# A change to a kernel

A Trainium2 kernel in raw Bass. Each change is traced through the code before it is run; then its result is given, and at the end why.

## The inputs

From the reference program:

~~~python
D_MODEL = 1024
BATCH = 1
SEQ = 512
DEPTH = 2
EPS_RMS = 1e-6
EPS_LN = 1e-5
W_CONV = D_MODEL
CONV_K = 31
W_POOL = D_MODEL
POOL_WINDOWS = (2, 4, 8, 16)
POOL_GROUPS = len(POOL_WINDOWS)
POOL_GW = W_POOL // POOL_GROUPS
W_EVEN_IN = 3 * W_CONV + 2 * W_POOL
W_EVEN_MIX = W_CONV + W_POOL
LRU_HEADS = 12
LRU_HD = 128
W_LRU = LRU_HEADS * LRU_HD
LRU_CONV_K = 4
LRU_C = 8.0
N_EVEN = (DEPTH + 1) // 2
N_ODD = DEPTH // 2
N_A_LAYERS = DEPTH // 2
N_B_LAYERS = DEPTH - N_A_LAYERS
SSM_GROUP = 16
SSM_GROUPS = D_MODEL // SSM_GROUP
SSM_STATE = 64
SSM_CHUNK = 128
DT_MIN = 1e-3
DT_MAX = 1e-1
HEAD_DIM = 64
N_HEADS = D_MODEL // HEAD_DIM
N_KV_HEADS = N_HEADS // 4
GQA_GROUP = N_HEADS // N_KV_HEADS
WINDOW = 128
ATTN_BLOCK = 128
ROPE_THETA = 500000.0
ROT_DIM = HEAD_DIM // 4
D_FF = 4 * D_MODEL
PLE_DIM = 256
RMS_EPS = 1e-6
NEG_INF = -1e30
_drawn_inputs = setup_inputs
def setup_inputs(seed=0):
    out = dict(first_inputs(seed))
    for name, value in second_inputs(seed + 1).items():
        if name != "x":
            out[name + "_2"] = value
    return out
def setup_inputs(seed=0):
    import zlib
    import numpy as np
    out = dict(_drawn_inputs(seed))
    spreads = {}
    factors = {'norm_even': 4.147,
     'conv_a_b': 8.0,
     'ln_a_g': 8.0,
     'ln_a_b': 8.0,
     'pool_b': 8.0,
     'norm_odd': 6.184,
     'b_rg': 8.0,
     'b_ig': 8.0,
     'norm_mix_2': 6.611,
     'ssm_lambda_re_2': 64.0,
     'ssm_log_dt_2': 2.714,
     'ssm_b_re_2': 3.684,
     'ssm_b_im_2': 3.704,
     'ssm_c_re_2': 3.753,
     'ssm_c_im_2': 3.718,
     'kv_norm_2': 8.0,
     'attn_sinks_2': 24.665,
     'norm_ple_2': 8.0,
     'norm_final_2': 7.99}
    for name, (base, spread) in spreads.items():
        noise = np.random.default_rng([zlib.crc32(name.encode()), seed]).standard_normal(out[name].shape)
        drawn = base * np.exp(spread * noise) if base else spread * noise
        out[name] = __import__('jax').numpy.asarray(drawn.astype(out[name].dtype))
    for name, factor in factors.items():
        out[name] = (out[name] * factor).astype(out[name].dtype)
    return out
~~~

## The kernel

This version passes the check below. Parts that the changes do not touch are left out, as marked.

~~~python
import itertools
import math
from collections import deque
from contextlib import ExitStack
import numpy as np
import concourse.bass as bass
from concourse import mybir
F32 = mybir.dt.float32
F32R = mybir.dt.float32r
ALU = mybir.AluOpType
ACT = mybir.ActivationFunctionType
AX = mybir.AxisListType
T = 512
# ... lines 14 to 84 left out
    def inc(self, name, key, by=1):
        s = self.sem(name)
        self.count[name] += by
        assert (name, key) not in self.value, (name, key)
        self.value[name, key] = self.count[name]
        return s, by
    def at(self, name, key):
        s = self.sem(name)
        assert self.known is None or (name, key) in self.known, (name, key)
        return s, self.known[name, key] if self.known else 1
class Banks:
    def __init__(self, aps):
        self.queue, self.bank = deque((ap, None) for ap in aps), {}
    def take(self, key, freed_by):
        ap, before = self.queue.popleft()
        self.queue.append((ap, freed_by if isinstance(freed_by, tuple) else (freed_by, key)))
        self.bank[key] = ap
        return ap, before
    def add(self, ap, before):
        self.queue.append((ap, before))
def program(nc, ctx, known, D):
    m = Signals(nc, ctx, known)
    inc, at = m.inc, m.at
    def sb(name, shape, dt=F32, c=ctx):
        return c.enter_context(nc.sbuf_tensor(name, shape, dt))
    H = sb("H", [128, 8, T])
# ... lines 111 to 116 left out
    MEAN = sb("MEAN", [128, 128])
# ... lines 118 to 120 left out
    SM = sb("SM", [128, 16])
# ... lines 122 to 130 left out
    ACC = sb("ACC", [128, T])
# ... lines 132 to 136 left out
    banks = Banks(psum[:6])
# ... lines 138 to 180 left out
    PJ = sb("PJ", [128, 8, T], F32, scope)
# ... lines 182 to 184 left out
    RK = sb("RK", [128, 4], F32, scope)
# ... lines 186 to 203 left out
    def vec(name, c):
        return VE[:, VCOL[name] + c:VCOL[name] + c + 1]
    def tmp(i):
        return TMP[:, i, 0:T]
# ... lines 208 to 222 left out
    def high(act, i):
# ... lines 224 to 226 left out
        act.activation(WH[:, i % NS, :], RAW[:, i % NR, :], ACT.Copy).then_inc(*inc("w_hi", i))
# ... lines 228 to 237 left out
    def linear(pe, what, xh, xl, chunks, freed_by, ready=None, between={}, first=False):
        i = IDX[what]
        wh, wl = weights(i)
        b, before = banks.take(what, freed_by)
        if before:
            pe.wait_ge(*at(*before))
        pe.wait_ge(*at("w_hi" if first or not ready else "w_lo", i))
# ... lines 245 to 278 left out
    def square(act, k, c, src, fast=False):
# ... lines 280 to 283 left out
        elif not (fast and c % 2) and c - 2 >= step:
            act.wait_ge(*at("acc", (k, c - 2)))
        act.activation(dst, src, ACT.Square).then_inc(*inc("sq", (k, c)))
    def add_square(pool, k, c, fast=False):
# ... lines 288 to 290 left out
        pool.wait_ge(*at("sq", (k, c)))
        if c > step:
            pool.wait_ge(*at("acc", (k, c - step)))
        pool.tensor_tensor(ACC[:, :], ACC[:, :], tmp(c % 2), ALU.add).then_inc(*inc("acc", (k, c)))
    def add_square2(dve, k, c):
        dve.wait_ge(*at("sq", (k, c)))
        if c > 3:
            dve.wait_ge(*at("acc2", (k, c - 2)))
        dve.tensor_tensor(acc2(k), acc2(k), tmp(1), ALU.add).then_inc(*inc("acc2", (k, c)))
    def stat_sums(pe, k, fast=False, pool=banks):
        b, before = pool.take(("sums", k), "stat_ms")
        if before:
            pe.wait_ge(*at(*before))
        pe.wait_ge(*at("acc", (k, 6 if fast else 7)))
        if fast:
            pe.wait_ge(*at("acc2", (k, 7)))
        sums = [ACC[:, :], acc2(k)] if fast else [ACC[:, :]]
# ... lines 308 to 311 left out
        last.then_inc(*inc("stat_sums", k))
    def stat_mean(dve, k, eps=1e-6):
        dve.wait_ge(*at("stat_sums", k))
        dve.tensor_scalar(SM[:, 4:8], banks.bank["sums", k][:, 0:4], eps, None, ALU.add).then_inc(
            *inc("stat_ms", ("sums", k)))
    def stat_root(pool, k):
        pool.wait_ge(*at("stat_ms", ("sums", k)))
        pool.tensor_tensor(SM[:, 8:12], SM[:, 4:8], SM[:, 0:4], ALU.pow).then_inc(*inc("stat_root", k))
    def stat_spread(pe, k, pool=banks):
        b, before = pool.take(("spread", k), "ln_n" if k == "ln" else "rs")
        if before:
            pe.wait_ge(*at(*before))
        pe.wait_ge(*at("stat_root", k))
# ... lines 325 to 328 left out
    def rs(k):
        return RS[:, NORMS.index(k) % 2, :]
    def stat_copy(act, k):
        act.wait_ge(*at("stat_spread", k))
        act.activation(rs(k), banks.bank["spread", k][:, :], ACT.Copy).then_inc(*inc("rs", ("spread", k)))
    def scaled(dve, out, what, k):
        dve.wait_ge(*at("unit", what))
        dve.wait_ge(*at("rs", ("spread", k)))
        return dve.tensor_tensor(out, banks.bank[what][:, :], rs(k), ALU.mult)
    def split_hi(act, k, c, dst, src, scale=1.0):
        act.activation(dst, src, ACT.Copy, scale=scale).then_inc(*inc("x_hi", (k, c)))
# ... lines 340 to 345 left out
    def add_to_h(dve, what, n, key, before=None):
# ... lines 347 to 349 left out
        dve.tensor_tensor(H[:, n, :], H[:, n, :], banks.bank[what][:, :], ALU.add).then_inc(*inc("h", key))
    def even_what(n):
        return EVEN_UNIT[EVEN[n][0]](EVEN[n][1])
    def sp_start(sp):
        sp.dma_start(VE[:, 0:8], D["vecs"][:, 0:8]).then_inc(*inc("ld_norm", 0, 16))
        for c in range(8):
            sp.dma_start(H[:, c, :], D["xT"][c]).then_inc(*inc(f"ld_h{c}", c, 16))
# ... lines 357 to 367 left out
        for _ in range(12):
# ... lines 369 to 398 left out
    def ln_mean(pe):
        b, before = banks.take("mean", "ln_sub")
        pe.wait_ge(*at(*before))
        pe.wait_ge(*at("conv_sum", 7))
        pe.matmul(b[:, :], MEAN[:, :], LS[:, :], start=True, stop=True).then_inc(*inc("ln_mean", 0))
# ... lines 404 to 406 left out
    def act_even(act):
# ... lines 408 to 420 left out
        act.activation(SP4[:, 0, :], SP4[:, 0, :], ACT.Exp, scale=-1.0).then_inc(*inc("sp4_a", 1))
# ... lines 422 to 437 left out
    def conv_first(act, p):
        for c in (2 * p, 2 * p + 1):
            act.wait_ge(*at("evac_d", ("in_even", 0, c)))
# ... lines 441 to 443 left out
            act.activation(CB[c % 2][:, :], UP[:, c, 0:T], ACT.Identity, bias=vec("conv_a_b", c),
                           scale=w).then_inc(*inc("conv0", c))
    def act_even_follow(act, n, s):
        kind, c = EVEN[n]
        what = even_what(n)
        if kind == "G" and s == 0:
            act.wait_ge(*at("evac_d", what))
            act.activation(tmp(2 + c % 2), tmp(2 + c % 2), ACT.Tanh, scale=0.5).then_inc(*inc("glu_tanh", c))
# ... lines 452 to 454 left out
        elif kind == "S" and s == 0:
            act.wait_ge(*at("evac_d", what))
            act.activation(E1hf[:, c, :], E1hf[:, c, :], ACT.Silu).then_inc(*inc("b_silu", c))
        elif kind == "P" and s == 1:
            for o in range(4 * c, 4 * c + 4):
                act.wait_ge(*at("evac_d", ("yb", o)))
                split_hi(act, "yb", o, E1h[:, o, :], E1lf[:, o, :], vec("pool_scale", o))
        elif kind == "F" and s == 0:
            act.wait_ge(*at("evac_d", what))
# ... lines 464 to 474 left out
    def act_ln(act, n):
        for i in range(9):
            if i < 8:
                act.wait_ge(*at("ln_n", i if i < 7 else ("spread", "ln")))
                if i > 1:
                    act.wait_ge(*at("x_lo", ("ya", i - 2)))
                act.activation(CB[i % 2][:, :], chunk(i), ACT.Silu, bias=vec("ln_a_b", i),
                               scale=vec("ln_a_g", i)).then_inc(*inc("ln_silu", i))
# ... lines 483 to 500 left out
    def dve_even(dve):
# ... lines 502 to 505 left out
        dve.memset(SM[:, 0:4], -0.5).then_inc(*inc("const_d", 0))
# ... lines 507 to 531 left out
    def dve_even_follow(dve, n, s, parameters):
        kind, c = EVEN[n]
        what = even_what(n)
        if kind == "G" and s == 0:
            if c > 1:
                dve.wait_ge(*at("evac_d", ("in_even", 0, c - 2)))
            scaled(dve, tmp(2 + c % 2), what, "even").then_inc(*inc("evac_d", what))
        elif kind == "A" and s == 0:
            dve.wait_ge(*at("unit", what))
            dve.wait_ge(*at("glu_sig", c))
            dve.tensor_tensor(chunk(c), banks.bank[what][:, :], tmp(2 + c % 2), ALU.mult).then_inc(*inc("evac_d", what))
        elif kind == "B" and s == 0:
# ... lines 544 to 547 left out
            scaled(dve, TMP[:, 4 + c % 2, 16:16 + T], what, "even").then_inc(*inc("evac_d", what))
# ... lines 549 to 553 left out
        elif kind == "S" and s == 0:
            scaled(dve, E1hf[:, c, :], what, "even").then_inc(*inc("evac_d", what))
        elif kind == "P" and s == 0:
            for o in range(4 * c, 4 * c + 4):
                dve.wait_ge(*at("unit", what if o % 4 == 3 else ("yb", o)))
                dve.wait_ge(*at("b_silu", o))
                dve.scalar_tensor_tensor(E1lf[:, o, :], banks.bank["yb", o][:, :], vec("pool_b", o), E1hf[:, o, :],
                                         ALU.add, ALU.mult).then_inc(*inc("evac_d", ("yb", o)))
# ... lines 562 to 564 left out
        elif kind == "F" and s == 0:
            scaled(dve, AG[:, c, :], what, "even").then_inc(*inc("evac_d", what))
        elif kind == "K" and s == 0:
# ... lines 568 to 576 left out
            elif c == 4:
                stat_mean(dve, "ln", 1e-5)
                dve.wait_ge(*at("stat_spread", "ln"))
                for i in range(10):
                    if i < 8:
                        dve.tensor_tensor(chunk(i), chunk(i), banks.bank["spread", "ln"][:, :], ALU.mult).then_inc(
# ... lines 583 to 636 left out
    def pool_even_follow(pool, n, s):
        kind, c = EVEN[n]
        what = even_what(n)
        if kind == "G" and s == 0:
# ... lines 641 to 644 left out
            pool.wait_ge(*at("rs", ("spread", "even")))
            pool.tensor_tensor(t, t, rs("even"), ALU.mult).then_inc(*inc("glu_sig", c))
        elif kind == "B" and s == 0:
            g = c // 2
            src = 4 + c % 2
            pool.wait_ge(*at("evac_d", what))
# ... lines 651 to 674 left out
    rbanks.bank = banks.bank
    def pe_odd(pe):
        for _ in range(2):
# ... lines 678 to 743 left out
    def act_odd(act):
        for n in range(len(ODD) + 3):
# ... lines 746 to 775 left out
            if kind == "R":
                for h in pair(c, 0) + pair(c, 1):
                    act.wait_ge(*at("evac_a", ("r", h)))
                    if h > 3:
                        act.wait_ge(*at("scan", h - 4))
                    act.activation(lru_t(h), GT[:, h % 4, :], ACT.Tanh, scale=SP4[:, 0, h:h + 1]).then_inc(*inc("lru_tanh", h))
# ... lines 782 to 787 left out
    def act_first(act, n):
        kind, c = ODD[n]
        if kind == "X":
            if c == 1:
                stat_copy(act, "odd")
            for h in xs_of(c):
                act.wait_ge(*at("xp", h))
                w = VE[:, VCOL["conv_c_w"] + 4 * h:VCOL["conv_c_w"] + 4 * h + 1]
                act.activation(own_bank("X", h), XP[:, h % 2, 0:T], ACT.Identity, bias=vec("conv_c_b", h),
                               scale=w).then_inc(*inc("xc0", h))
# ... lines 798 to 804 left out
    def act_gates(act, heads):
        for h in heads:
# ... lines 807 to 809 left out
            act.activation(GT[:, h % 4, :], banks.bank["r", h][:, :], ACT.Sigmoid,
                           bias=vec("b_rg", h)).then_inc(*inc("evac_a", ("r", h)))
# ... lines 812 to 814 left out
            act.activation(IX[:, h % 8, :], banks.bank["i", h][:, :], ACT.Sigmoid,
                           bias=vec("b_ig", h)).then_inc(*inc("evac_a", ("i", h)))
    def act_last(act, n, s):
# ... lines 818 to 825 left out
        elif kind == "Q" and s == 0:
            for i in (2 * c, 2 * c + 1):
# ... lines 828 to 830 left out
                act.activation(sq_buf(i), H[:, i, :], ACT.Square).then_inc(*inc("sq", ("final", i)))
# ... lines 832 to 835 left out
    def lru_exp(act, h):
# ... lines 837 to 840 left out
        act.activation(lru_e(h), GT[:, h % 4, :], ACT.Exp, scale=SP4[:, 1, h:h + 1]).then_inc(*inc("lru_exp", h))
# ... lines 842 to 892 left out
    def dve_last(dve, n, s):
        kind, c = ODD[n]
        what = odd_what(n)
# ... lines 896 to 903 left out
        elif kind == "Q" and s == 0:
            for i in (2 * c, 2 * c + 1):
                dve.wait_ge(*at("unit", what if i % 2 else ("q4", i)))
                dve.wait_ge(*at("h", ("out_odd", 0, i)))
                dve.tensor_tensor(H[:, i, :], H[:, i, :], banks.bank["q4", i][:, :], ALU.add).then_inc(*inc("h", ("q4", i)))
# ... lines 909 to 956 left out
    def act_params(act, part):
# ... lines 958 to 960 left out
        elif part == 1:
            act.wait_ge(*at("par", "lre_dt"))
            act.activation(FT[:, 1, :], sw(1), ACT.Exp, scale=4.0).then_inc(*inc("par_a", "decay"))
# ... lines 964 to 1023 left out
        for _ in range(10):
# ... lines 1025 to 1063 left out
        tt(sw(4), sw(4), sw(0), ALU.mult, name="coef")
# ... lines 1065 to 1098 left out
    def act_iota(act):
        act.wait_ge(*at("scan", 10))
        act.activation(CB[0][:, 0:128], CO[:, CC["iota"]:CC["iota"] + 128], ACT.Copy).then_inc(*inc("iota", 0))
    def act_turns(act, q):
# ... lines 1103 to 1106 left out
        act.activation(y, y, ACT.Sin, bias=SM2[:, 24:25], scale=-2 * PI).then_inc(*inc("cos", (q, 1)))
        act.activation(x, x, ACT.Sin, scale=-2 * PI).then_inc(*inc("sin", q))
# ... lines 1109 to 1123 left out
    def act_b(act):
        act.wait_ge(*at("bx_zero", 0))
        act.wait_ge(*at("bb", 1))
        for r in range(2):
            for par in range(2):
                ps = slice(64 * par, 64 * par + 64)
                act.activation(BX[ps, r, :, 16 * par:16 * par + 16], BB[ps, r, :, :], ACT.Copy,
                               scale=-1.0 if r else 1.0).then_inc(*(inc("bx", 0) if r and par else inc("bx_part", (r, par))))
# ... lines 1132 to 1179 left out
    def act_pad(act, kind, q):
# ... lines 1181 to 1186 left out
        for r in range(2):
            act.wait_ge(*at(f"{kind}_sum", (q, r)))
            for par in range(2):
# ... lines 1190 to 1194 left out
                act.activation(o, job_buf(kind, q)[2 * r][ps], ACT.Copy).then_inc(
# ... lines 1196 to 1198 left out
    def pe_square_sums(pe, chunks):
        for c in chunks:
            if c == 0:
                _, before = banks.take(("sums", "final"), "stat_ms")
                pe.wait_ge(*at(*before))
            b = banks.bank["sums", "final"]
            pe.wait_ge(*at("sq", ("final", c)))
# ... lines 1206 to 1208 left out
            last.then_inc(*(inc("stat_sums", "final") if c == 7 else inc("sq_mm", c)))
    def pe_norms(pe):
        b, before = banks.take(("spread", "mix"), "ssm_mix")
        pe.wait_ge(*at(*before))
        pe.wait_ge(*at("stat_root", "final"))
# ... lines 1214 to 1216 left out
        b, before = banks.take(("spread", "final"), "rs")
# ... lines 1218 to 1221 left out
    def dve_norms(dve):
        b = banks.bank["sums", "final"]
        dve.wait_ge(*at("stat_sums", "final"))
        dve.tensor_scalar(SM2[:, 8:12], b[:, 0:8:2], 1e-6, None, ALU.add).then_inc(*inc("first_ms", 0))
        dve.wait_ge(*at("first_ms", 0))
        dve.scalar_tensor_tensor(SM2[:, 12:16], SM2[:, 8:12], 1e-6, b[:, 1:8:2], ALU.mult, ALU.add).then_inc(
            *inc("stat_ms", ("sums", "final")))
    def pool_norms(pool):
        pool.wait_ge(*at("stat_ms", ("sums", "final")))
        pool.tensor_tensor(SM2[:, 16:24], SM2[:, 8:16], SM2[:, 0:8], ALU.pow).then_inc(*inc("stat_root", "final"))
    def u_buf(q):
        u = tmp(q % 2) if q else banks.bank["u0"][:, :]
# ... lines 1234 to 1236 left out
    def dve_u(dve, q):
# ... lines 1238 to 1240 left out
        elif q == 1:
            dve.wait_ge(*at("rs", ("spread", "mix")))
        dve.scalar_tensor_tensor(u_buf(q).rearrange("p j c -> p c j"), steps(H[:, q, :]), G12[:, q:q + 1],
                                 steps(banks.bank["spread", "mix"][:, :]), ALU.mult, ALU.mult).then_inc(
            *(inc("ssm_mix", ("spread", "mix")) if q == 1 else inc("ssm_u", q)))
    def u_part(q):
        return tmp(8) if q % 2 else ACC[:, :]
    def pool_u(pool, q):
        pool.wait_ge(*at("rs", ("spread", "mix")))
        if q > 3:
            pool.wait_ge(*at("u_made", q - 2))
        pool.tensor_tensor(u_part(q), H[:, q, :], rs("mix"), ALU.mult).then_inc(*inc("u_part", q))
    def act_u(act, q):
# ... lines 1254 to 1256 left out
        act.activation(u_buf(q).rearrange("p j c -> p c j"), steps(u_part(q)), ACT.Copy, scale=G12[:, q:q + 1]).then_inc(
# ... lines 1258 to 1265 left out
    def act_u4(act):
        act.wait_ge(*at("ssm_u", 0))
        for j in range(4):
            for pr in (1, 3):
                o, x = copy_u4(j, pr)
                act.activation(o, x, ACT.Copy).then_inc(*(inc("u4_a", 0) if (j, pr) == (3, 3) else inc("u4_a", (j, pr))))
    def sp_u(sp, q):
        sp.wait_ge(*(at("u_made", q) if q > 1 else at("ssm_mix", ("spread", "mix"))))
# ... lines 1274 to 1301 left out
    def pe_transposes(pe, q):
        pe.wait_ge(*at("px", q))
        for r in range(2):
            b, before = banks.take(("mt", q, r), "mt")
# ... lines 1306 to 1309 left out
    def act_transposes(act, q):
        if q > 1:
            act.wait_ge(*at("v_mm", (q - 2, 1)))
        for r in range(2):
            act.wait_ge(*at("px_t", (q, r)))
            act.activation(MT[:, q % 2, r, :, :].rearrange("p a b -> p (a b)"), banks.bank["mt", q, r][:, :],
                           ACT.Copy).then_inc(*inc("mt", ("mt", q, r)))
    def pe_toeplitz(pe, q):
        z = q % 3
        b, before = banks.take(("tt", q), "tt_copy")
# ... lines 1320 to 1334 left out
    def act_toeplitz(act, q):
# ... lines 1336 to 1341 left out
        for j in range(4):
            act.activation(TT[32 * j:32 * j + 32, z, :, 32 * j:128], bv[:, :, 0:128 - 32 * j], ACT.Copy).then_inc(
                *inc("tt_copy", ("tt", q) if j == 3 else (q, j)))
    def pe_v(pe, q):
        for r in range(2):
            b, before = vbanks.take(("v", q, r), "state")
# ... lines 1348 to 1357 left out
    def act_decay(act, q):
# ... lines 1359 to 1363 left out
        act.activation(z, FT[:, 1, 4 * q:4 * q + 4].unsqueeze(2).to_broadcast([128, 4, 128]), ACT.Copy).then_inc(
            *inc("decay_all", q))
        act.wait_ge(*at("decay_all", q))
        act.activation(z[:, :, 0:1], z[:, :, 0:1], ACT.Copy, scale=0.0).then_inc(*inc("decay", q))
    def dve_turn_in(dve, q):
        c, s = (t[:, q, :, :].rearrange("p g c -> p (g c)") for t in (COS, SIN))
        vr, vi = (banks.bank["v", q, r][:, :] for r in range(2))
        t0, t1 = tmp(2), tmp(3)
# ... lines 1372 to 1411 left out
    def pe_y(pe, q):
        z = q % 3
        b, before = ybanks.take(("y", q), "gelu")
# ... lines 1415 to 1437 left out
    vbanks.bank = ybanks.bank = banks.bank
    def pe_ssm(pe):
        for _ in range(4):
# ... lines 1441 to 1445 left out
        b, before = banks.take("u0", "u4_d")
# ... lines 1447 to 1527 left out
    def pe_glu_start(pe, chunks):
        for what in GLU[:3]:
            i = IDX[what]
            wh, wl = weights(i)
            if chunks[0] == 0:
                _, before = banks.take(what, "evac_a" if what[2] > 7 else "evac_d")
# ... lines 1534 to 1536 left out
            for c in chunks:
                pe.wait_ge(*at("g_lo7" if c == 7 else "g_lo", ("g", c)))
                ws = slice(128 * c, 128 * c + 128)
# ... lines 1540 to 1542 left out
    def pe_glu(pe):
        pe_glu_start(pe, range(7, 8))
        for what in GLU[3:]:
            linear(pe, what, P0h, P0l, range(8), "evac_a" if what[2] > 7 else "evac_d")
    def act_glu(act):
        for n in range(9):
            if n < 8:
# ... lines 1550 to 1554 left out
                act.activation(tmp(2 + n % 2), banks.bank[gate][:, :], ACT.Sigmoid).then_inc(*inc("evac_a", gate))
                highs(act, IDX[gate] + 5)
            if n > 0:
                norm_in_act(act, "mlp0", n - 1, [("mlp0", P1h, vec("norm_mlp", n - 1))], ("glu", n - 1))
    def dve_glu(dve):
        for n in range(9):
            if n < 8:
                value = ("glu", 0, n)
                s = tmp(2 + n % 2)
                if n == 0:
                    dve.wait_ge(*at("rs", ("spread", "final")))
                    dve.wait_ge(*at("u_part", 7))
                dve.scalar_tensor_tensor(H[:, n, :], H[:, n, :], vec("final_norm", n), rs("final"), ALU.mult,
                                         ALU.mult).then_inc(*inc("h", ("final", n)))
                dve.wait_ge(*at("unit", value))
                dve.wait_ge(*at("evac_a", ("glu", 0, 8 + n)))
                dve.tensor_tensor(s, s, banks.bank[value][:, :], ALU.mult).then_inc(*inc("evac_d", value))
                dve.wait_ge(*at("evac_d", value))
                dve.wait_ge(*at("h", ("final", n)))
                h = H[:, n, :].rearrange("p (c i) -> p c i", i=4)
                dve.tensor_tensor(h, h, s.rearrange("p (i c) -> p c i", i=4), ALU.add).then_inc(*inc("h", ("glu", n)))
            if n > 0:
                split_lo_scaled(dve, "mlp0", n - 1, P1l[:, n - 1, :], H[:, n - 1, :], vec("norm_mlp", n - 1),
# ... lines 1578 to 1585 left out
    def p_buf(l, kc):
        return PB[:, kc, :] if l else tmp(4 + kc)
# ... lines 1588 to 1596 left out
    def pe_proj(pe, l, h, pool=banks):
        what = (f"proj{l}", 0, h)
# ... lines 1599 to 1601 left out
        for n in range(4):
            c = 4 * h + n
            b, before = pool.take(("pj", l, c), "evac_a")
            pe.wait_ge(*at(*before))
            for kc in range(2):
                if h == 0 and n == 0:
                    pe.wait_ge(*at("x_lo", (("p", l), kc)))
                ws = slice((n * 2 + kc) * 128, (n * 2 + kc) * 128 + 128)
# ... lines 1610 to 1614 left out
                if kc == 1:
                    last.then_inc(*inc("unit", what if n == 3 else ("pj", l, c)))
                yield
    def act_proj(act, l, chunks):
        for c in chunks:
            h, n = c // 4, c % 4
            act.wait_ge(*at("unit", (f"proj{l}", 0, h) if n == 3 else ("pj", l, c)))
            act.activation(PJ[:, c, :], banks.bank["pj", l, c][:, :], ACT.Copy).then_inc(*inc("evac_a", ("pj", l, c)))
# ... lines 1623 to 1628 left out
    def mlp_tmp(q, c):
        return tmp(2 + c % 4)
    def pe_mlp(pe, l):
        k = f"mlp{l}"
        for part, q in MLP:
            for c in range(8):
                what = (f"{part}{l}", 0, 8 * q + c) if part == "up" else (f"down{l}", q, c)
                if part == "up":
                    linear(pe, what, *mlp_norm(l), range(8), "evac_d", k if (q, c) == (0, 0) else None)
                else:
                    linear(pe, what, *mlp_split(l, q), range(8), "h", (f"hidden{l}", q) if c == 0 else None)
                if (part, q, c) == ("up", 0, 0):
                    stat_sums(pe, k)
                elif (part, q, c) == ("up", 0, 1):
                    stat_spread(pe, k)
    def act_mlp(act, l):
        k = f"mlp{l}"
        for part, q in MLP:
            for c in range(8):
                what = (f"{part}{l}", 0, 8 * q + c) if part == "up" else (f"down{l}", q, c)
                highs(act, IDX[what] + 4)
                if part == "up":
                    if (q, c) == (0, 0):
                        continue
# ... lines 1653 to 1656 left out
                elif q == 3:
                    norm_in_act(act, f"ple{l}", c, [(f"ple{l}", mlp_norm(l)[0], vec("norm_ple", 8 * l + c))], what)
    def act_hidden(act, l, q, c):
        s = mlp_tmp(q, c)
        act.wait_ge(*at("evac_d", (f"up{l}", 0, 8 * q + c)))
        act.activation(mlp_split(l, q)[0][:, c, :], s, ACT.Square)
        act.activation(s, s, ACT.Square).then_inc(*inc("x_hi", ((f"hidden{l}", q), c)))
    def dve_hidden(dve, l, q, c):
        what = (f"up{l}", 0, 8 * q + c)
        dve.wait_ge(*at("unit", what))
        dve.wait_ge(*at("rs", ("spread", f"mlp{l}")))
        dve.scalar_tensor_tensor(mlp_tmp(q, c), banks.bank[what][:, :], 0.0, rs(f"mlp{l}"), ALU.max,
                                 ALU.mult).then_inc(*inc("evac_d", what))
# ... lines 1670 to 1672 left out
    def dve_mlp(dve, l):
        for part, q in MLP:
            for c in range(9):
                if part == "up":
                    if (q, c) == (0, 0):
                        stat_mean(dve, f"mlp{l}")
                        continue
# ... lines 1680 to 1685 left out
                else:
# ... lines 1687 to 1689 left out
                    if q == 3 and c > 0:
                        xh, xl = mlp_norm(l)
                        split_lo_scaled(dve, f"ple{l}", c - 1, xl[:, c - 1, :], H[:, c - 1, :],
                                        vec("norm_ple", 8 * l + c - 1), xh[:, c - 1, :])
    def pool_mlp(pool, l):
        for part, q in MLP:
            for c in range(8):
                what = (f"{part}{l}", 0, 8 * q + c) if part == "up" else (f"down{l}", q, c)
                lows(pool, IDX[what] + 4)
                if (part, q, c) == ("up", 0, 0):
                    stat_root(pool, f"mlp{l}")
                elif part == "down" and q == 3:
                    add_square(pool, f"ple{l}", c)
    def pe_ple(pe, l):
        for n in range(8):
            linear(pe, (f"gate{l}", 0, n), *mlp_norm(l), range(8), ("h", ("ple", l, n)), f"ple{l}" if n == 0 else None)
            if n == 0:
                stat_sums(pe, f"ple{l}")
            elif n == 1:
                stat_spread(pe, f"ple{l}")
    def ple_outs(n):
        return [("kv", P2h, vec("kv_norm", n)), ("att", P0h, vec("norm_mix", 8 + n))]
    def ple_bank(l, c):
        return banks.bank[f"gate{l}", 0, c][:, :]
    def act_ple(act):
        for n in range(8):
            if n == 0:
                highs(act, IDX[("gate0", 0, n)] + 4)
                continue
            if n == 1:
                stat_copy(act, "ple0")
                act_ple_gate(act, 0, 0)
            act_ple_gate(act, 0, n)
            highs(act, IDX[("gate0", 0, n)] + 4)
            for c in [0, 1] if n == 1 else [n]:
                norm_in_act(act, "att", c, ple_outs(c), ("ple", 0, c))
    def act_last_ple(act):
        for n in range(8):
            if n == 0:
                highs(act, IDX[("gate1", 0, n)] + 4)
                continue
# ... lines 1731 to 1736 stand in the diff
                act_last_chunk(act, c)
    def act_last_chunk(act, c):
# ... lines 1739 to 1744 stand in the diff
    def dve_ple_sum(dve, l, c):
        s = ple_bank(l, c)
        dve.wait_ge(*at("ple_sig", (l, c)))
        dve.wait_ge(*at("evac_a", ("pj", l, c)))
        dve.tensor_tensor(s, s, PJ[:, c, :], ALU.mult).then_inc(*inc("ple_y", (l, c)))
        dve.wait_ge(*at("ple_y", (l, c)))
        dve.wait_ge(*at("h", (f"down{l}", 3, c)))
        dve.tensor_tensor(H[:, c, :], H[:, c, :], s, ALU.add).then_inc(*inc("h", ("ple", l, c)))
    def dve_kv(dve, c):
        split_lo_scaled(dve, "kv", c, P2l[:, c, :], H[:, c, :], vec("kv_norm", c), P2h[:, c, :])
    def dve_q_in(dve, chunks):
        for c in chunks:
            split_lo_scaled(dve, "att", c, P0l[:, c, :], H[:, c, :], vec("norm_mix", 8 + c), P0h[:, c, :])
    def dve_ple(dve):
        stat_mean(dve, "ple0")
        for c in range(8):
            if c != 1:
                scaled(dve, ple_bank(0, c), ("gate0", 0, c), "ple0").then_inc(*inc("evac_d", ("gate0", 0, c)))
            if c == 0:
                scaled(dve, ple_bank(0, 1), ("gate0", 0, 1), "ple0").then_inc(*inc("evac_d", ("gate0", 0, 1)))
            if c > 1:
                dve_kv(dve, c - 1)
            dve_ple_sum(dve, 0, c)
            if c == 1:
                dve_kv(dve, 0)
            if c in (2, 3, 4):
                dve_q_in(dve, [c - 2])
        dve_kv(dve, 7)
# ... lines 1773 to 1778 stand in the diff
                scaled(dve, ple_bank(1, 1), ("gate1", 0, 1), "ple1").then_inc(*inc("evac_d", ("gate1", 0, 1)))
            dve_ple_sum(dve, 1, c)
    def pool_ple(pool, l):
        for n in range(9):
            if n < 8:
                lows(pool, IDX[(f"gate{l}", 0, n)] + 4)
                if n == 0:
                    stat_root(pool, f"ple{l}")
            if l == 0 and n < 8:
                add_square(pool, "att", n)
            elif l and n < 7:
                add_square(pool, "out", n)
    def rope_bufs(key):
        kind, n = key
        if kind == "k":
            return tmp(2 * n), tmp(2 * n + 1)
        return RP[:, 2 * (n % 2), :], RP[:, 2 * (n % 2) + 1, :]
    def rope_what(key):
        return ("wk" if key[0] == "k" else "wq", 0, key[1])
    def rope_out(key):
        return KT[:, key[1], :] if key[0] == "k" else Q[:, key[1], :]
    def dve_rope_in(dve, key):
        what = rope_what(key)
        if key[0] == "q" and key[1] < 2:
            dve.wait_ge(*at("unit", ("wv", 0, 1)))
        elif key[0] == "q":
            dve.wait_ge(*at("rope", ("q", key[1] - 2)))
        scaled(dve, rope_bufs(key)[0], what, "att").then_inc(*inc("evac_d", what))
    def pe_rope(pe, key):
        b, before = banks.take(("rot", key), "rope_m")
        pe.wait_ge(*at(*before))
        pe.wait_ge(*at("evac_d", rope_what(key)))
# ... lines 1811 to 1826 left out
    def pe_values(pe, hf):
        what = ("wv", 0, hf)
        wh, wl = weights(IDX[what])
        pe.wait_ge(*at("w_lo", IDX[what]))
        for tb in range(4):
            if hf == 0:
                _, before = banks.take(("v", tb), "evac_a")
                pe.wait_ge(*at(*before))
            o = banks.bank["v", tb][:, 0:256]
            for kc in range(4):
                c = 4 * hf + kc
                ts, ws = slice(128 * tb, 128 * tb + 128), slice(256 * kc, 256 * kc + 256)
# ... lines 1839 to 1845 left out
    def act_values(act):
        act.wait_ge(*at("v_root", 0))
        for tb in range(4):
            act.wait_ge(*at("unit", ("v", tb) if tb < 3 else ("wv", 0, 1)))
            act.activation(V[:, tb, :], banks.bank["v", tb][:, 0:256], ACT.Copy,
                           scale=RK[:, tb:tb + 1]).then_inc(*inc("evac_a", ("v", tb)))
    def place(n):
        kv, blk = n // 4, n % 4
        return kv, blk, (128 if blk == 0 else 0), (128 if blk == 0 else 256), slice(64 * (kv % 2), 64 * (kv % 2) + 64)
    def pe_scores(pe, n):
        kv, blk, k0, nk, p_ = place(n)
        ks = slice(128 * blk - 128 + k0, 128 * blk + 128)
        for hp in range(2):
            b, before = banks.take(("s", n, hp), "att_s")
# ... lines 1860 to 1866 left out
    def s_buf(n, hp):
        return tmp(2 * (n % 2) + hp)
# ... lines 1869 to 1916 left out
    def wt_buf(n, hf):
        return tmp(4 + 2 * (n % 2) + hf)
    def pe_weights(pe, n):
        for hf in halves(n):
            b, before = banks.take(("wt", n, hf), "evac_a")
# ... lines 1922 to 1928 left out
    def act_weights(act, n):
        for hf in halves(n):
# ... lines 1931 to 1933 left out
            act.activation(wt_buf(n, hf), banks.bank["wt", n, hf][:, :], ACT.Copy).then_inc(*inc("evac_a", ("wt", n, hf)))
    def pe_out(pe, n):
        kv, blk, k0, nk, p_ = place(n)
        b, before = banks.take(("o", n), "x_lo")
        pe.wait_ge(*at(*before))
        if n == 0:
            pe.wait_ge(*at("evac_a", ("v", 3)))
        for i, hf in enumerate(halves(n)):
            pe.wait_ge(*at("evac_a", ("wt", n, hf)))
# ... lines 1943 to 1945 left out
    def out_parts(n):
        kv, blk, k0, nk, p_ = place(n)
        cs, ts = slice(4 * (kv // 2), 4 * (kv // 2) + 4), slice(128 * blk, 128 * blk + 128)
# ... lines 1949 to 1956 left out
    def pe_att(pe):
        linear(pe, ("wk", 0, 0), P2h, P2l, range(8), "evac_d", "kv")
        stat_sums(pe, "att")
        linear(pe, ("wk", 0, 1), P2h, P2l, range(8), "evac_d")
# ... lines 1961 to 1965 left out
        for n in range(4):
            linear(pe, ("wq", 0, n), P0h, P0l, range(8), "evac_d")
            if n:
                pe_rope(pe, ("q", n - 1))
        linear(pe, ("wq", 0, 4), P0h, P0l, range(8), "evac_d", between={3: lambda: pe_rope(pe, ("q", 3))})
        for _ in range(2):
            fbanks.queue.append(banks.queue.popleft())
        products = pe_fill(pe)
        def fill(n, after):
            for _ in range(FILL.get(n, (4, 8))[after]):
# ... lines 1976 to 1989 left out
        for j in range(4):
            for _ in pe_wo(pe, "wob", j, banks):
                pass
    fbanks = Banks([])
    fbanks.bank = banks.bank
# ... lines 1995 to 2001 left out
    def pe_queries(pe, n):
        what = ("wq", 0, n)
        wh, wl = weights(IDX[what])
        b, before = fbanks.take(what, "evac_d")
        pe.wait_ge(*at(*before))
        pe.wait_ge(*at("w_hi", IDX[what]))
        for c in range(8):
            ws = slice(128 * c, 128 * c + 128)
# ... lines 2010 to 2019 left out
    def wo_unit(part, n):
        return (part, 0, n // 2) if n % 2 else (part, "half", n // 2)
    def wo_sum(part, n):
        return ("wo", 0, n) if part == "wob" else (part, n)
    def pe_wo(pe, part, j, pool):
        what = (part, 0, j)
        wh, wl = weights(IDX[what])
        first = 4 if part == "wob" else 0
        pe.wait_ge(*at("w_lo", IDX[what]))
        if j == 0:
            pe.wait_ge(*at("x_lo", ("o", 15 if first else 7)))
        for m in range(2):
            n = 2 * j + m
            b, before = pool.take((part, n), ("h", wo_sum(part, n)))
            pe.wait_ge(*at(*before))
            for kc in range(4):
                ws = slice((4 * m + kc) * 128, (4 * m + kc) * 128 + 128)
                pe.matmul(b[:, :], wh[:, ws], P1h[:, first + kc, :], start=kc == 0, stop=False)
                yield
                pe.matmul(b[:, :], wl[:, ws], P1h[:, first + kc, :], start=False, stop=False)
                yield
                last = pe.matmul(b[:, :], wh[:, ws], P1l[:, first + kc, :], start=False, stop=kc == 3)
# ... lines 2042 to 2044 left out
    def dve_wo(dve, part, n):
        dve.wait_ge(*at("unit", wo_unit(part, n)))
        dve.wait_ge(*at("h", wo_sum("woa", n) if part == "wob" else ("ple", 0, n)))
        dve.tensor_tensor(H[:, n, :], H[:, n, :], banks.bank[part, n][:, :], ALU.add).then_inc(
            *inc("h", wo_sum(part, n)))
    def act_att(act):
# ... lines 2051 to 2069 left out
        for n in range(8):
            norm_in_act(act, "mlp1", n, [("mlp1", P0h, vec("norm_mlp", 8 + n))], ("wo", 0, n))
            if n % 2 == 0:
                highs(act, IDX[("wob", 0, n // 2)] + 4)
    def dve_att(dve):
        dve_q_in(dve, (3, 4))
        stat_mean(dve, "att")
        dve_q_in(dve, (5, 6))
        dve.wait_ge(*at("stat_root", "att"))
        dve.tensor_copy(RK[:, :], SM[:, 8:12]).then_inc(*inc("v_root", 0))
# ... lines 2080 to 2112 left out
        dve_wo(dve, "woa", 7)
        for n in range(9):
            if n < 8:
                dve_wo(dve, "wob", n)
            if n > 0:
                split_lo_scaled(dve, "mlp1", n - 1, P0l[:, n - 1, :], H[:, n - 1, :], vec("norm_mlp", 7 + n),
                                P0h[:, n - 1, :])
    def pool_att(pool):
        lows(pool, IDX[("wk", 0, 0)] + 4)
        stat_root(pool, "att")
        lows(pool, IDX[("wv", 0, 0)] + 4)
        pool_rope_cos(pool, ("k", 0))
        pool_rope_cos(pool, ("k", 1))
        for n in range(5):
            if n:
                pool_rope_cos(pool, ("q", n - 1))
            lows(pool, IDX[("wq", 0, n)] + 4)
        for n in range(18):
            if n and n - 1 in ROT_AT:
                pool_rope_cos(pool, ("q", ROT_AT[n - 1]))
            if 0 < n < 17:
                pool_weights(pool, n - 1)
            if n - 1 in FILLED:
                lows(pool, IDX[FILLED[n - 1]] + 4)
        lows(pool, IDX[("woa", 0, 3)] + 4)
        for n in range(8):
            add_square(pool, "mlp1", n)
            if n in (0, 2, 4, 7):
                lows(pool, IDX[("wob", 0, n // 2)] + 4)
    OUT = {}
# ... lines 2143 to 2149 stand in the diff
        x = 128 * (c % 4)
        last = pe.transpose(out_bank(j, c // 4)[:, x:x + 128], PJ[:, c, 128 * j:128 * j + 128], ident)
        if c % 4 == 3:
            last.then_inc(*inc("turned", (j, c // 4)))
    def pe_end(pe):
# ... lines 2155 to 2189 stand in the diff
        pe_odd(pe)
        pe_ssm(pe)
        pe_glu(pe)
        for h in range(2):
            for _ in pe_proj(pe, 0, h):
                pass
        pe_mlp(pe, 0)
        pe_ple(pe, 0)
        pe_att(pe)
        pe_mlp(pe, 1)
        pe_ple(pe, 1)
        pe_end(pe)
    def scalar(act):
        act_even(act)
        act_odd(act)
        act_ssm(act)
        act_p(act, 0)
        act_glu(act)
        for h in range(2):
            highs(act, IDX[("proj0", 0, h)] + 4)
            act_proj(act, 0, range(4 * h, 4 * h + 4))
        act_mlp(act, 0)
        act_ple(act)
        act_att(act)
        act_mlp(act, 1)
        act_last_ple(act)
        act_end(act)
    def vector(dve):
        dve_even(dve)
        dve_odd(dve)
# ... lines 2220 to 2277 left out
def matrices(x):
# ... lines 2279 to 2281 left out
    return {
# ... lines 2283 to 2285 left out
        "up1": x["w_up_2"][1], "down1": x["w_down_2"][1], "gate0": x["w_ple_gate_2"][0],
        "gate1": x["w_ple_gate_2"][1], "proj0": x["w_ple_proj_2"][0], "proj1": x["w_ple_proj_2"][1],
# ... lines 2288 to 2306 left out
    for i, what in enumerate(order):
# ... lines 2308 to 2407 left out
~~~

## The check

Each version is built for the chip and then run in the instruction-level simulator with its race detector on. The run must end, and the outputs must be finite and agree with the reference within bounds. A version can fail by a data race, a semaphore race, a deadlock, NaN or inf, wrong values, a read of memory that it has not written, or a refusal by the build. The simulator fills memory that was never written with NaN and refuses most reads of bytes that still belong to an earlier tile.

## Change 1, to the kernel above

~~~diff
--- before.py
+++ after.py
@@ -1731,6 +1731,9 @@
             if n == 1:
                 stat_copy(act, "ple1")
                 act_ple_gate(act, 1, 0)
+            if n == 7:
+                act_last_halves(act)
+                continue
             act_ple_gate(act, 1, n)
             highs(act, IDX[("gate1", 0, n)] + 4)
             for c in [0, 1] if n == 1 else [n]:
@@ -1739,6 +1742,36 @@
         act.wait_ge(*at("h", ("ple", 1, c)))
         square(act, "out", c, H[:, c, :])
         act.activation(PJ[:, c, :], H[:, c, :], ACT.Copy, scale=vec("norm_final", c)).then_inc(*inc("weighted", c))
+    def half(t):
+        return slice(256 * t, 256 * t + 256)
+    def act_last_halves(act):
+        b = ple_bank(1, 7)
+        for t in range(2):
+            act.wait_ge(*at("evac_d", ("last", t)))
+            act.activation(b[:, half(t)], b[:, half(t)], ACT.Sigmoid).then_inc(*inc("ple_sig", ("last", t)))
+        for t in range(2):
+            if t:
+                act.wait_ge(*at("h", ("ple", 1, 7)))
+            else:
+                act.wait_ge(*at("h", ("last", 0)))
+                act.wait_ge(*at("acc", ("out", 5)))
+            act.activation(tmp(1)[:, half(t)], H[:, 7, half(t)], ACT.Square).then_inc(*inc("sq", ("last", t)))
+            act.activation(PJ[:, 7, half(t)], H[:, 7, half(t)], ACT.Copy, scale=vec("norm_final", 7)).then_inc(
+                *inc("weighted", (7, t)))
+    def dve_last_halves(dve):
+        b, what = ple_bank(1, 7), ("gate1", 0, 7)
+        dve.wait_ge(*at("unit", what))
+        dve.wait_ge(*at("rs", ("spread", "ple1")))
+        for t in range(2):
+            dve.tensor_tensor(b[:, half(t)], b[:, half(t)], rs("ple1")[:, half(t)], ALU.mult).then_inc(*inc("evac_d", ("last", t)))
+        dve.wait_ge(*at("evac_a", ("pj", 1, 7)))
+        dve.wait_ge(*at("h", ("down1", 3, 7)))
+        for t in range(2):
+            dve.wait_ge(*at("ple_sig", ("last", t)))
+            dve.tensor_tensor(b[:, half(t)], b[:, half(t)], PJ[:, 7, half(t)], ALU.mult).then_inc(*inc("ple_y", ("last", t)))
+            dve.wait_ge(*at("ple_y", ("last", t)))
+            dve.tensor_tensor(H[:, 7, half(t)], H[:, 7, half(t)], b[:, half(t)], ALU.add).then_inc(
+                *(inc("h", ("ple", 1, 7)) if t else inc("h", ("last", 0))))
     def act_ple_gate(act, l, n):
         act.wait_ge(*at("evac_d", (f"gate{l}", 0, n)))
         act.activation(ple_bank(l, n), ple_bank(l, n), ACT.Sigmoid).then_inc(*inc("ple_sig", (l, n)))
@@ -1773,6 +1806,9 @@
     def dve_last_ple(dve):
         stat_mean(dve, "ple1")
         for c in range(8):
+            if c == 7:
+                dve_last_halves(dve)
+                continue
             if c != 1:
                 scaled(dve, ple_bank(1, c), ("gate1", 0, c), "ple1").then_inc(*inc("evac_d", ("gate1", 0, c)))
             if c == 0:
@@ -2143,7 +2179,7 @@
     def out_bank(j, half):
         return OUT["out", j, half]
     def pe_turn(pe, c, j):
-        pe.wait_ge(*at("weighted", c))
+        pe.wait_ge(*(at("weighted", (7, j // 2)) if c == 7 else at("weighted", c)))
         if ("out", j, c // 4) not in OUT:
             OUT["out", j, c // 4], before = banks.take(("out", j, c // 4), "out")
             pe.wait_ge(*at(*before))
@@ -2155,35 +2191,46 @@
         assert len(banks.queue) == 8
         b, before = banks.take(("sums", "out"), "stat_ms")
         pe.wait_ge(*at(*before))
-        def sums(x, first=False, last=False):
-            for j in range(4):
+        def sums(x, blocks, first=False, last=False):
+            for j in blocks:
                 p = pe.matmul(b[:, j:j + 1], x[:, j * 128:j * 128 + 128], MEAN[:, 0:1],
-                              start=first and j == 0, stop=last and j == 3)
+                              start=first and j == 0, stop=last and j % 2 == 1)
             return p
         pe.wait_ge(*at("acc", ("out", 6)))
-        sums(ACC[:, :], first=True)
-        for j in range(3):
+        sums(ACC[:, :], range(4), first=True)
+        for j in range(2):
             for c in range(7):
                 pe_turn(pe, c, j)
-        pe.wait_ge(*at("sq", ("out", 7)))
-        sums(tmp(1), last=True).then_inc(*inc("stat_sums", "out"))
+        pe.wait_ge(*at("sq", ("last", 0)))
+        sums(tmp(1), (0, 1), last=True).then_inc(*inc("stat_sums", ("last", 0)))
+        for c in range(7):
+            pe_turn(pe, c, 2)
+        pe.wait_ge(*at("sq", ("last", 1)))
+        sums(tmp(1), (2, 3), last=True).then_inc(*inc("stat_sums", ("last", 1)))
         for j in range(3):
             pe_turn(pe, 7, j)
         for c in range(8):
             pe_turn(pe, c, 3)
     def act_end(act):
-        act.wait_ge(*at("stat_root", "out"))
         for j in range(4):
+            act.wait_ge(*at("stat_root", ("last", j // 2)))
             act.wait_ge(*at("turned", (j, 0)))
             act.activation(Q[:, 2 * j, :], out_bank(j, 0)[:, :], ACT.Copy, scale=SM[:, 8 + j:9 + j]).then_inc(*inc("out_a", j))
     def dve_end(dve):
-        stat_mean(dve, "out")
-        dve.wait_ge(*at("stat_root", "out"))
+        b = banks.bank["sums", "out"]
+        for t in range(2):
+            dve.wait_ge(*at("stat_sums", ("last", t)))
+            dve.tensor_scalar(SM[:, 4 + 2 * t:6 + 2 * t], b[:, 2 * t:2 * t + 2], 1e-6, None, ALU.add).then_inc(
+                *(inc("stat_ms", ("sums", "out")) if t else inc("stat_ms", ("last", 0))))
         for j in range(4):
+            dve.wait_ge(*at("stat_root", ("last", j // 2)))
             dve.wait_ge(*at("turned", (j, 1)))
             dve.tensor_scalar(Q[:, 2 * j + 1, :], out_bank(j, 1)[:, :], SM[:, 8 + j:9 + j], None, ALU.mult).then_inc(*inc("out_d", j))
     def pool_end(pool):
-        stat_root(pool, "out")
+        for t in range(2):
+            pool.wait_ge(*(at("stat_ms", ("sums", "out")) if t else at("stat_ms", ("last", 0))))
+            pool.tensor_tensor(SM[:, 8 + 2 * t:10 + 2 * t], SM[:, 4 + 2 * t:6 + 2 * t], SM[:, 0:2], ALU.pow).then_inc(
+                *inc("stat_root", ("last", t)))
     def tensor(pe):
         pe.wait_ge(*at("const_d", 0))
         pe_even(pe)
~~~

### Trace

1. Hunks in order.
 - `act_last_ple`: trip n = 7 calls `act_last_halves` and skips the ordinary gate, `highs` and chunk work.
 - New `half`, `act_last_halves` and `dve_last_halves`: 256-column halves of `ple_bank(1, 7)` (PSUM), `H[:, 7]`, `PJ[:, 7]`, `tmp(1)`; new keys in `evac_d`, `ple_sig`, `ple_y`, `h`, `sq`, `weighted`.
 - `dve_last_ple`: c = 7 goes to the halves.
 - `pe_turn`: waits `("weighted", (7, j // 2))` for c = 7.
 - `pe_end`: `sums` over block lists, in two parts.
 - `act_end`, `dve_end`, `pool_end`: statistics per pair of columns of `SM`.

2. Key check. `evac_d ("gate1", 0, 7)` is no longer incremented. Its printed waiter is `act_ple_gate(act, 1, 7)`, which is skipped too. The bank of gate1 chunk 7 is freed by `("h", ("ple", l, n))`, still incremented at t = 1. `("ple_sig", (1, 7))` and `("ple_y", (1, 7))` were awaited only in `dve_ple_sum`, also skipped. `("sq", ("out", 7))`, `("stat_sums", "out")` and `("stat_root", "out")` lose their waits in the same diff. `("stat_ms", ("sums", "out"))` is still incremented at t = 1, which the bank rotation needs. Each increment stays on the engine that had it.

3. Skipped `highs(act, IDX[("gate1", 0, 7)] + 4)`. Would a later weight be lost? The order table and the body of `highs` are left out. No printed product on the PE follows `pe_ple(pe, 1)` except sums and transposes, which use no streamed weights.

4. Dependencies between engines for chunk 7. DVE: `unit`, `rs`, multiply half 0 (`evac_d last 0`), multiply half 1 (`evac_d last 1`), then `ple_sig last 0`. ACT: `evac_d last 0`, sigmoid half 0, `evac_d last 1`, sigmoid half 1, then `h last 0`. DVE: product half 0, `ple_y`, add to `H` half 0, then half 1 likewise. No wait points backward, so no cycle. Each half's data passes multiply, sigmoid, product and add with a wait at each step.

5. Is the order on the bank also sufficient, beyond the bytes? `b = ple_bank(1, 7)` is `banks.bank["gate1", 0, 7][:, :]`, one [128, 512] fp32 bank of 2 KiB. Half 0 is bytes 0 to 1023 and half 1 is bytes 1024 to 2047 of that same bank, in all four quadrants.
 At t = 0 DVE executes `dve.tensor_tensor(b[:, half(t)], b[:, half(t)], rs("ple1")[:, half(t)], ALU.mult)` and increments `evac_d last 0`. The next DVE instruction is the same on half 1, with no wait in front of it. ACT passes `act.wait_ge(*at("evac_d", ("last", t)))` with t = 0 at just that increment and runs `act.activation(b[:, half(t)], b[:, half(t)], ACT.Sigmoid)`. So ACT reads and writes columns 0 to 255 while DVE reads and writes columns 256 to 511. No semaphore relates the two.
 The Trainium skill's PSUM page says that ScalarE and VectorE on one bank and quadrant collide even at disjoint columns, that the hardware does not arbitrate, and that guarding must be per bank and quadrant. Disjoint bytes therefore do not close the question. It stays open as a bank conflict.

6. The same bank one stage later. After `ple_sig last 0`, DVE runs `b[:, half(0)] * PJ`. ACT meanwhile has gone on to sigmoid half 1, needing only `evac_d last 1`, already given. Nothing orders sigmoid half 1 against DVE's product of half 0; DVE waits for `ple_sig last 1` only at t = 1. That is a second unordered pair on the bank.
 In the former path, `act_ple_gate` waited for the whole-bank `evac_d`, and `dve_ple_sum` for the whole-bank `ple_sig`, so the two engines alternated.

7. The sums bank. PE writes columns 0 to 3 with `ACC` (start at j = 0 only), then columns 0 and 1 with `tmp(1)`, and increments `stat_sums last 0`. DVE reads `b[:, 0:2]` for `stat_ms last 0`. PE goes on to the transposes of j = 2, waits for `sq last 1` and writes columns 2 and 3 of the same bank. Does `sq last 1` imply that DVE's read is complete? ACT squares half 1 after `h ("ple", 1, 7)`, which DVE posts at the end of `dve_last_halves`, before `dve_end`. The read comes later on DVE, so no order exists: a PE write may meet a VectorE read in one bank. The seven transposes make overlap less likely in time, but they do not order it.

8. Accumulation flags. Only j = 0 of the `ACC` pass has start, clearing the bits of the whole bank; columns 1 to 3 then overwrite, and the `tmp(1)` pass adds. No second start follows, so the delayed columns 2 and 3 keep their partial sums. The values are right.

9. `tmp(1)` as square buffer. Chunk 5 used it last, and ACT waits for `acc ("out", 5)` before overwriting half 0. Half 1 follows on the same queue. PE waits per half: blocks 0 and 1 cover columns 0 to 255, blocks 2 and 3 cover 256 to 511. This closes at `pe.wait_ge(*at("sq", ("last", 0)))` and its t = 1 partner.

10. `H` and `PJ`. ACT reads `H[:, 7]` half 0 after `h last 0`, half 1 after the final `h`. `PJ[:, 7]` half t is overwritten by ACT only after `h`, which follows `ple_y` of that half, and so the DVE read. `PJ` is SBUF, where disjoint halves are harmless. `pe_turn(7, j)` reads 128 columns at 128j, within half j // 2.

11. `SM`. DVE writes 4:6 and 6:8; Pool raises to the power of `SM[:, 0:2]`, which holds -0.5 from the memset of `SM[:, 0:4]`; results land in 8:10 and 10:12. ACT and DVE scale by `SM[:, 8 + j]` after `stat_root last j // 2`. All operands of Pool are in SBUF, so the operands are legal.

12. Output banks. Eight are taken after the sums bank, in a queue of eight; the last, (3, 1), can reuse the sums bank only after the `stat_ms` at t = 1. The reordered turns keep the order j = 0, 1, 2, 3, and `turned` increments in the order it did before: (0,0), (1,0), (2,0), then the rest. ACT and DVE read different `out_bank` banks.

13. Weighing. Values, keys, waits and operand rules hold. The finding is in the halves of the gate bank: ACT's sigmoid of half 0 and DVE's multiply of half 1 are unordered on every schedule, and start at nearly one moment. The sigmoid of half 1 against the product of half 0, and the sums bank, are further pairs. The first met is the gate bank, so the forecast is a race reported as a PSUM bank conflict. What remains doubtful is only whether the check counts disjoint columns of one bank.

Verdict before the run: it fails with a data race (chance of passing: 17 in 100).

### Result

The version failed with a data race.

~~~text
PsumBankConflict: PSUM bank conflict (core 0): Activation READ(B0) and the earlier DVE WRITE(B0) both use PSUM bank 0, partitions 0-31, and nothing orders them: the earlier instruction is DVE instruction #1287 and engine Activation is only synchronized with DVE instructions through #1286.
Prior Instruction I-14610 : DVE TensorTensor out=[dt.float32@B0_set+256:[[512, 128], [1, 256]]] in=[dt.float32@B0_set+256:[[512, 128], [1, 256]], dt.float32@RS_set+768:[[1024, 128], [1, 256]]] op=AluOpType.mult  update:S[evac_d]++1
Current Instruction I-11595 : ACT Activation wait:S[evac_d]>=146 out=[dt.float32@B0_set:[[512, 128], [1, 256]]] in=[dt.float32@B0_set:[[512, 128], [1, 256]], 0, 1, 0] func=ActivationFunctionType.Sigmoid  update:S[ple_sig]++1
~~~

## Trying a fix

Step 5 found it: Activation, synchronized through DVE #1286, runs sigmoid half 0 beside DVE #1287's half 1 (`B0_set+256`) on bank 0. Steps 6 and 7 name the sibling pairs. The gate halves need an SBUF buffer; PE must await `stat_ms` `("last", 0)` before resuming the sums.

~~~diff
--- before.py
+++ after.py
@@ -1746,5 +1746,5 @@
         return slice(256 * t, 256 * t + 256)
     def act_last_halves(act):
-        b = ple_bank(1, 7)
+        b = tmp(2)
         for t in range(2):
             act.wait_ge(*at("evac_d", ("last", t)))
@@ -1760,9 +1760,9 @@
                 *inc("weighted", (7, t)))
     def dve_last_halves(dve):
-        b, what = ple_bank(1, 7), ("gate1", 0, 7)
+        g, b, what = ple_bank(1, 7), tmp(2), ("gate1", 0, 7)
         dve.wait_ge(*at("unit", what))
         dve.wait_ge(*at("rs", ("spread", "ple1")))
         for t in range(2):
-            dve.tensor_tensor(b[:, half(t)], b[:, half(t)], rs("ple1")[:, half(t)], ALU.mult).then_inc(*inc("evac_d", ("last", t)))
+            dve.tensor_tensor(b[:, half(t)], g[:, half(t)], rs("ple1")[:, half(t)], ALU.mult).then_inc(*inc("evac_d", ("last", t)))
         dve.wait_ge(*at("evac_a", ("pj", 1, 7)))
         dve.wait_ge(*at("h", ("down1", 3, 7)))
@@ -2207,4 +2207,5 @@
             pe_turn(pe, c, 2)
         pe.wait_ge(*at("sq", ("last", 1)))
+        pe.wait_ge(*at("stat_ms", ("last", 0)))
         sums(tmp(1), (2, 3), last=True).then_inc(*inc("stat_sums", ("last", 1)))
         for j in range(3):
~~~

Only DVE now reads the gate bank; sigmoid and product halves meet in SBUF on disjoint bytes. The new PE wait follows `stat_sums` `("last", 0)`, which DVE needs, so no cycle arises. The risk is `tmp(2)`: its last printed user is the hidden MLP buffer, which DVE overwrites in rotation without further waits, but left-out lines likely hold its last reads. A fault hidden in the tail is also possible. Chance of passing: 87 in 100.

The patched version stopped with an error in the simulator.

~~~text
RuntimeError: I-9177: start=False matmul into B3 outside an open accumulation group in that PSUM bank (none started, already stopped, or the data belongs to another group): missing start=True?
~~~

### A second try, on top of the first

The run shows no bank conflict any more; another fault now stops it in the sums bank. The message says that a `start=False` matmul into B3 meets no open accumulation group. In `sums(tmp(1), (0, 1), last=True)` the expression `stop=last and j % 2 == 1` stops at j = 1 the group that `sums(ACC[:, :], range(4), first=True)` started at j = 0. Blocks 2 and 3 then continue that stopped group with `start=False`. The change's new stop expression set this off. Trace step 8 weighed only the starts. A repair has to give each half a complete group: `ACC` and `tmp(1)` over blocks 0 and 1, then, after `stat_ms` `("last", 0)`, both over blocks 2 and 3. Moving the stop to j = 3 would leave DVE reading an open group.

~~~diff
--- before.py
+++ after.py
@@ -2195,8 +2195,8 @@
             for j in blocks:
                 p = pe.matmul(b[:, j:j + 1], x[:, j * 128:j * 128 + 128], MEAN[:, 0:1],
-                              start=first and j == 0, stop=last and j % 2 == 1)
+                              start=first and j % 2 == 0, stop=last and j % 2 == 1)
             return p
         pe.wait_ge(*at("acc", ("out", 6)))
-        sums(ACC[:, :], range(4), first=True)
+        sums(ACC[:, :], range(2), first=True)
         for j in range(2):
             for c in range(7):
@@ -2208,4 +2208,5 @@
         pe.wait_ge(*at("sq", ("last", 1)))
         pe.wait_ge(*at("stat_ms", ("last", 0)))
+        sums(ACC[:, :], (2, 3), first=True)
         sums(tmp(1), (2, 3), last=True).then_inc(*inc("stat_sums", ("last", 1)))
         for j in range(3):
~~~

Each group now starts, adds and stops over its own two columns. The second start clears only the written-bits, after DVE has read columns 0 and 1, and DVE's later read takes columns 2 and 3 alone. `ACC` has no printed writer after chunk 6, so its later read is sound. No count changes. The remaining risk is a further hidden fault in the output tail or in left-out lines, which outweighs doubt over the groups. Chance of passing: 88 in 100.

The patched version passed the check.

The run confirms that the patched version passes; it was not run on a chip. The patch cures the named fault: sigmoid and products run in SBUF, still in halves. The added PE wait orders the sums bank, but no run tested that hunk alone. It gives up some overlap: the `ACC` sums of blocks 2 and 3 now come after DVE's first read. That `tmp(2)` is free rests partly on left-out lines, as the first forecast says. The tries say that the gate halves "need" an SBUF buffer and that a repair "has to" give each half a complete group, and both are too strong: waits over the whole bank would also have ordered the gate bank, and a single group stopped at j = 3, as in the base kernel, would also serve if DVE read the sums only after that stop.

## Why change 1 failed

The rule that decides the case, in the message and on the Trainium skill's PSUM page, is that engines must be ordered by bank and quadrant, not by address.

In the base kernel, `act_ple_gate` waited for the whole bank's `evac_d`, and `dve_ple_sum` for the whole bank's `ple_sig`.

The second fault has its own rule: in the check, a `start=False` matmul issued as here must fall inside a group that is open in its bank, and a stop on any column, in the same quadrants, ends it. The base kernel stopped only at j = 3 of the last pass.

A chip would be exposed to the first fault: that page reports an error, wrong reads and dropped writes when such accesses overlap. Whether these two overlap is not run. The early stop is different: the page reports no observable effect of `last_mm` on hardware, so that refusal shows no wrong value on a chip. In splitting the group the second try therefore only satisfies the check.

The trace in hindsight. Step 5 decided it, with exactly the pair printed.

Step 6's second pair is not named by a message; it follows from the waits, and the patched version has no such access in PSUM. Step 7's pair in the sums bank is likewise unnamed but follows from the waits; the patched version orders it with the wait for `stat_ms` `("last", 0)`.

Step 8 weighed the starts and not the stops, so the second refusal went unforeseen. Step 13's doubt about disjoint columns is settled: the check counts them. Its "start at nearly one moment" is a guess, since no timing is printed. Step 3 rested on the left-out body of `highs` and the order table.

To carry over. When a whole-bank PSUM handoff between any two of TensorE, VectorE and ScalarE is split into column ranges, check the order of every pair of engines on the entire bank and quadrant. A semaphore for one range does not order the ranges that the engine works on after it. When an accumulation group is split, check its stops as well as its starts.
